# A change to a kernel

A Trainium2 kernel in raw Bass for eight cores. Each change is traced through the code before it is run; then its result is given, and at the end why.

## The inputs

From the reference program:

~~~python
D_MODEL = 1024
BATCH = 16
SEQ = 2048
DEPTH = 1
MEM_LEN = 256
D_S5 = D_MODEL // 2
D_LRU = D_MODEL - D_S5
S5_GROUP = 16
S5_GROUPS = D_S5 // S5_GROUP
S5_STATE = 64
LRU_HEADS = 8
LRU_HEAD_DIM = D_LRU // LRU_HEADS
CONV_WIDTH = 4
LRU_C = 8.0
D_FF = 4 * D_MODEL
CA_HEADS = 4
CA_HEAD_DIM = D_MODEL // CA_HEADS
D_IN = D_S5 + 2 * D_LRU
ALPHA = (2 * DEPTH) ** 0.25
BETA = (8 * DEPTH) ** -0.25
LN_EPS = 1e-5
RMS_EPS = 1e-6
def setup_inputs(seed: int = 0) -> dict:
    key = jax.random.key(seed)
    ks = iter(jax.random.split(key, 48))
    nrm = lambda shape, s: s * jax.random.normal(next(ks), shape, jnp.float32)
    L = DEPTH
    x = jax.random.normal(next(ks), (BATCH, SEQ, D_MODEL), jnp.float32)
    mem = jax.random.normal(next(ks), (BATCH, MEM_LEN, D_MODEL), jnp.float32)
    n = jnp.arange(S5_STATE, dtype=jnp.float32)
    s5_a_re = -0.5 + nrm((L, S5_GROUPS, S5_STATE), 0.01)
    s5_a_im = jnp.pi * n + nrm((L, S5_GROUPS, S5_STATE), 0.01)
    s5_log_dt = jax.random.uniform(next(ks), (L, S5_GROUPS), jnp.float32,
                                   math.log(1e-3), math.log(1e-1))
    u_a = jax.random.uniform(next(ks), (L, D_LRU), jnp.float32, 0.9, 0.999)
    a0 = u_a ** (1.0 / LRU_C)
    lru_lambda = jnp.log(a0) - jnp.log1p(-a0)
    return {
        "x": x,
        "mem": mem,
        "ln_in_g": 1.0 + nrm((D_MODEL,), 0.02),
        "ln_in_b": nrm((D_MODEL,), 0.02),
        "w_in": nrm((L, D_MODEL, D_IN), D_MODEL ** -0.5),
        "s5_a_re": s5_a_re,
        "s5_a_im": s5_a_im,
        "s5_log_dt": s5_log_dt,
        "s5_b_re": nrm((L, S5_GROUPS, S5_STATE, S5_GROUP), (2.0 * S5_GROUP) ** -0.5),
        "s5_b_im": nrm((L, S5_GROUPS, S5_STATE, S5_GROUP), (2.0 * S5_GROUP) ** -0.5),
        "s5_c_re": nrm((L, S5_GROUPS, S5_GROUP, S5_STATE), (2.0 * S5_STATE) ** -0.5),
        "s5_c_im": nrm((L, S5_GROUPS, S5_GROUP, S5_STATE), (2.0 * S5_STATE) ** -0.5),
        "s5_d": nrm((L, S5_GROUPS, S5_GROUP), 1.0),
        "s5_w_glu": nrm((L, D_S5, D_S5), D_S5 ** -0.5),
        "s5_b_glu": nrm((L, D_S5), 0.02),
        "conv_w": nrm((L, CONV_WIDTH, D_LRU), CONV_WIDTH ** -0.5),
        "conv_b": nrm((L, D_LRU), 0.02),
        "lru_w_a": nrm((L, LRU_HEADS, LRU_HEAD_DIM, LRU_HEAD_DIM), LRU_HEAD_DIM ** -0.5),
        "lru_b_a": nrm((L, LRU_HEADS, LRU_HEAD_DIM), 0.02),
        "lru_w_x": nrm((L, LRU_HEADS, LRU_HEAD_DIM, LRU_HEAD_DIM), LRU_HEAD_DIM ** -0.5),
        "lru_b_x": nrm((L, LRU_HEADS, LRU_HEAD_DIM), 0.02),
        "lru_lambda": lru_lambda,
        "g_s5": 1.0 + nrm((L, D_S5), 0.02),
        "g_lru": 1.0 + nrm((L, D_LRU), 0.02),
        "w_mix_out": nrm((L, D_MODEL, D_MODEL), BETA * D_MODEL ** -0.5),
        "ln1_g": 1.0 + nrm((L, D_MODEL), 0.02),
        "ln1_b": nrm((L, D_MODEL), 0.02),
        "mem_ln_g": 1.0 + nrm((L, D_MODEL), 0.02),
        "mem_ln_b": nrm((L, D_MODEL), 0.02),
        "w_q": nrm((L, D_MODEL, D_MODEL), D_MODEL ** -0.5),
        "w_k": nrm((L, D_MODEL, D_MODEL), D_MODEL ** -0.5),
        "w_v": nrm((L, D_MODEL, D_MODEL), BETA * D_MODEL ** -0.5),
        "w_o": nrm((L, D_MODEL, D_MODEL), BETA * D_MODEL ** -0.5),
        "ln2_g": 1.0 + nrm((L, D_MODEL), 0.02),
        "ln2_b": nrm((L, D_MODEL), 0.02),
        "w_ff1": nrm((L, D_MODEL, D_FF), BETA * D_MODEL ** -0.5),
        "w_ff2": nrm((L, D_FF, D_MODEL), BETA * D_FF ** -0.5),
        "ln3_g": 1.0 + nrm((L, D_MODEL), 0.02),
        "ln3_b": nrm((L, D_MODEL), 0.02),
    }
~~~

## The kernel

This version passes the check below. Parts that the changes do not touch are left out, as marked.

~~~python
import math
import numpy as np
import concourse.bass as bass
import concourse.mybir as mybir
from concourse.bass_utils import run_bass_kernel_spmd
F32 = mybir.dt.float32
BF16 = mybir.dt.bfloat16
AF = mybir.ActivationFunctionType
ALU = mybir.AluOpType
NCORES = 8
D = 1024
SEQ = 2048
NTOK = 4096
# ... lines 14 to 16 left out
LN_EPS = 1e-5
RMS_EPS = 1e-6
NT = 512
NCH = NTOK // NT
PI = math.pi
VC = {}
# ... lines 23 to 65 left out
class Count:
# ... lines 67 to 69 left out
    def mark(self, ins):
        self.value += 1
        ins.then_inc(self.sem, 1)
        return self.sem, self.value
# ... lines 74 to 81 left out
def build_program():
    nc = bass.Bass("TRN2", target_bir_lowering=False)
    PE, ACT, DVE, POOL, SP = nc.tensor, nc.scalar, nc.vector, nc.gpsimd, nc.sync
    S = Sems(nc)
# ... lines 86 to 98 left out
    for name, n in [("in", 3), ("k", 2), ("v", 2), ("glu", 1), ("mix", 2), ("q", 2), ("o", 2), ("ff1a", 4), ("ff2a", 4),
                    ("ff1b", 4), ("ff2b", 4)]:
        cols = 2048 if name == "glu" else 4096
        W32[name] = din("w_" + name, [n, 128, cols])
        WBF[name] = nc.dram_tensor("bf_" + name, [n, 128, cols], BF16).ap()
    outT = nc.dram_tensor("outT", [D, NTOK], F32, kind="ExternalOutput").ap()
    xT_v = xT.rearrange("(kt p) n -> p kt n", p=128)
    memT_v = memT.rearrange("(kt p) n -> p kt n", p=128)
    outT_v = outT.rearrange("(kt p) n -> p kt n", p=128)
# ... lines 108 to 111 left out
    bank = [nc.alloc_psum_tensor(f"bank{i}", [128, 512], F32) for i in range(8)]
    ar = Arena(nc, nc.sbuf_base + 31 - (nc.sbuf_base + 31) % 32)
    vecs = ar.new("vecs", [128, NV], F32)
    ones_ln = ar.new("ones_ln", [128, 128], BF16)
# ... lines 116 to 147 left out
    VV = ar.new("VV", [128, 2, D], BF16)
    at_r = ar.at
    R = [ar.new(f"R{i}", [128, 8, NT], F32) for i in range(2)]
    ba = ar.new("ba", [128, 8, NT], BF16)
    bb = ar.new("bb", [128, 8, NT], BF16)
    E = ar.new("E", [128, 4, NT], BF16)
    at_xm = ar.at
    x_mean = ar.new("x_mean", [128, NT], F32)
    x_t = ar.new("x_t", [128, NT], F32)
    h2b = ar.new("h2b", [128, 8, NT], BF16)
    ffb = ar.new("ffb", [128, 16, NT], BF16)
# ... lines 159 to 162 left out
    y_mean = ar.new("y_mean", [128, NT], F32)
    y_t = ar.new("y_t", [128, NT], F32)
# ... lines 165 to 167 left out
    yxb = ar.new("yxb", [128, 4, NT], BF16)
    ar.at = at_xm
    P = [ar.new(f"P{i}", [128, 4, MEM], BF16) for i in range(2)]
    ar.at = at_ysq
    ysq = ar.new("ysq", [128, 8, NT], BF16)
# ... lines 173 to 182 left out
    NX = [(xt, n_xb, UG, hb)] + [(R[1], xb1, sq1, hb1)] + [(xt, n_xb, UG, hb)] * (NCH - 2)
    U = UG[:, 0:4]
# ... lines 185 to 249 left out
    def vc(name, i):
        c = VC[name] + i
        return vecs[:, c:c + 1]
    def periods(f, x, y, z, each):
        live = {"f": f, "x": (step for n in range(NCH) for step in x(n)),
                "y": (step for n in range(NCH) for step in y(n)), "z": (step for n in range(NCH) for step in z(n))}
        for s in FIRST + [s for s in SCHED if s != "z"] + 5 * SCHED + LAST:
            assert next(live[s], "end") != "end", s
            each()
        for s in "fxyz":
            assert next(live[s], "end") == "end", s
    def mixers(f):
        return (step for n in range(1, NCH) for step in f(n))
    def prologue(f, ahead):
        for i, _ in enumerate(f(0)):
            yield i + 1
            if i + 1 in AHEAD:
# ... lines 267 to 272 stand in the diff
    BX = Banks(bank[3:6])
    BY = Banks(bank[0:3])
    def claim(banks, key, sem, value):
        i = banks.n % len(banks.banks)
        banks.n += 1
        if banks.free[i] is not None:
            PE.wait_ge(*banks.free[i])
        banks.free[i] = (S[sem], value)
        banks.table[key] = banks.banks[i]
        return banks.banks[i]
# ... lines 283 to 287 left out
    def landing(kind):
        which = ("cast" if kind == "cast" else "ring") + str(len(landed) % 4)
        loads[which] = loads.get(which, 0) + 1
        landed.append((S[which], 16 * loads[which]))
    def ring_take(name, k, sem, value):
        n = len(tiles)
        if name in ("b", "c"):
            tiles.append(((sc_b if name == "b" else sc_c)[k], name, None, (S[sem], value)))
        elif name in ("k", "v"):
            tiles.append((W32[name][k], "cast", None, (S[sem], value)))
        elif (name, k) in kept:
            tiles.append((WBF[name][k], kept[name, k], None, (S[sem], value)))
        else:
            kept[name, k] = n
            tiles.append((W32[name][k], "cast", WBF[name][k], (S[sem], value)))
        landing(tiles[n][1])
        PE.wait_ge(*landed[n])
# ... lines 305 to 318 stand in the diff
        for step in prologue(pe_f, ahead):
            if step == 13:
                pe_setup_in()
                pe_setup_lags()
            elif step == 18:
                pe_setup_shifts()
            elif step == 25:
                bm = claim(BX, "mm", "m_mean", 2)
                bq = claim(BX, "mq", "m_var", 1)
                stats("m_", 0, bm, bq, m_xb, 1, m_sq, 2)
            elif 34 <= step < 50:
# ... lines 330 to 332 left out
    def pe_setup_in():
        PE.wait_ge(S["d_ident"], 16)
        PE.wait_ge(S["su_G"], 4)
        for q in range(16):
            b = claim(BY, ("T", q), "su_T", q + 1)
            for half in range(2):
                for ri in range(2):
                    c0 = 256 * half + 128 * ri
                    ins = PE.transpose(b[:, c0:c0 + 128], Gall[:, ri, q, half].rearrange("p a b -> p (a b)"), ident[:])
            ins.then_inc(S["su_tr"], 1)
    def pe_setup_lags():
        PE.wait_ge(S["su_F0"], 1)
        for i in range(2):
            b = claim(BY, ("Z", i), "su_zd", i + 1)
            for q8 in range(8):
                q = 8 * i + q8
                for half in range(2):
                    c0 = 64 * q8 + 32 * half
                    for ri in range(2):
                        ins = PE.matmul(b[:, c0:c0 + 32], Gall[:, ri, q, half].rearrange("p a b -> p (a b)"),
                                        F0[:, ri, q, :], start=ri == 0, stop=ri == 1)
            ins.then_inc(S["su_zp"], 1)
    def pe_setup_shifts():
        PE.wait_ge(S["consts"], 3)
        PE.wait_ge(S["su_zd"], 2)
        for j in range(4):
            for i in range(3):
                b = claim(BY, ("W", j, i), "su_w", 3 * j + i + 1)
                for to in range(4):
                    up = (96, 96, 128)[i] - 32 * to
                    ins = PE.matmul(b[:].rearrange("p (q s) -> p q s", q=4)[:, :, 32 * to:32 * to + 32], wide[:, up:up + 128],
                                    Zs[:, 4 * j:4 * j + 4, (1, 0, 0)[i], :], start=True, stop=True)
                ins.then_inc(S["su_wp"], 1)
    kv_w = [None]
    def pe_memory(g):
# ... lines 368 to 372 left out
        for kt in range(8):
            if g < 8:
                w = kv_w[0][:].rearrange("p (g kt c) -> p g kt c", g=4, kt=8)
                ins = PE.matmul(b[:], w[:, g % 4, kt, :], memb[:, kt, :], start=kt == 0, stop=kt == 7)
            else:
                w = kv_w[0][:].rearrange("p (kt c) -> p kt c", kt=8)
                ins = PE.matmul(b[:], memb[:, kt, g % 4 * 128:g % 4 * 128 + 128], w[:, kt, :], start=kt == 0, stop=kt == 7)
        ins.then_inc(S["kv_mm"], 1)
    def pe_linear(banks, key, name, rhs, mm, ev, n0):
        for m in range(W32[name].shape[0] * 4):
# ... lines 383 to 385 left out
            for kt in range(8):
                ins = PE.matmul(b[:], w[:, m % 4, kt, :], rhs(kt), start=kt == 0, stop=kt == 7)
# ... lines 388 to 390 left out
    def pe_states_in(n, j, w):
        b = claim(BF, ("B", n, j), "st_ab", 4 * n + j + 1)
        for kq in range(4):
            for ri in range(2):
                for half in range(2):
                    c0 = 256 * ri + 64 * kq
                    ins = PE.matmul(b[:, c0:c0 + 64], w[:, 4 * (j % 2) + kq, half, ri, :],
                                    U4[:, j, kq, 64 * half:64 * half + 64], start=half == 0, stop=half == 1)
        ins.then_inc(S["st_ps"], 1)
    def pe_states_out(n, j):
# ... lines 401 to 412 left out
        for kq in range(4):
            for half in range(2):
# ... lines 415 to 418 left out
                for ri in range(2):
                    ins = PE.matmul(o, wf[:, kq, half, ri, :], Hprev[:, j, ri, kq, :], start=False, stop=ri == 1)
# ... lines 421 to 426 left out
    def pe_glu(n, w, m0):
        for m in (m0, m0 + 1):
            b = claim(BF, ("g", n, m), "sg", 4 * n + m + 1)
            for kt in range(4):
                ins = PE.matmul(b[:], w[:, kt, m * 128:(m + 1) * 128], U[:, kt, :], start=kt == 0, stop=kt == 3)
# ... lines 432 to 439 left out
    def pe_rms(f, n, sq4):
        b = claim(BF, (f, n), f + "var", n + 1)
        PE.wait_ge(S[f + "sq"], n + 1)
        for t in range(4):
            ins = PE.matmul(b[:], ones_rms[:], sq4[:, t, :], start=t == 0, stop=t == 3)
        ins.then_inc(S[f + "ps"], 1)
    def pe_f(n):
        x, xb, sq, h = NX[n]
# ... lines 448 to 451 left out
        bm = claim(norm_banks(n), ("nm", n), "n_mean", 2 * (n + 1))
        bq = claim(norm_banks(n), ("nq", n), "n_var", n + 1)
        stats("n_", n, bm, bq, xb, n + 1, sq, 2 * (n + 1))
        yield
        for _ in range(4):
# ... lines 457 to 493 left out
        for _ in range(4):
# ... lines 495 to 515 left out
    def pe_scores(n, hd):
        PE.wait_ge(S["q_ev"], 8 * n + 2 * hd + 2)
        for i in range(2):
            b = claim(BX, ("s", n, hd, i), "ex", 16 * n + 4 * hd + 2 * i + 2)
            for tb in (2 * i, 2 * i + 1):
                for kk in range(2):
                    ins = PE.matmul(b[:, 256 * (tb % 2):256 * (tb % 2) + 256], bb[:, 2 * hd + kk, tb * 128:(tb + 1) * 128],
                                    KT[:, 2 * hd + kk, :], start=kk == 0, stop=kk == 1)
            ins.then_inc(S["sc"], 1)
    def pe_probs(n, hd):
# ... lines 526 to 528 left out
        for mt in range(2):
            b = claim(BX, ("t", n, hd, mt), "pt", 8 * n + 2 * hd + mt + 1)
            for tb in range(4):
                ins = PE.matmul(b[:, tb * 128:(tb + 1) * 128], P[hd % 2][:, tb, mt * 128:(mt + 1) * 128], ident_b[:],
                                start=True, stop=True)
            ins.then_inc(S["tr"], 1)
    def pe_x_stats(k):
        bm = claim(BX, ("xm", k), "x_mean", 2 * k + 2)
        bq = claim(BX, ("xq", k), "x_var", k + 1)
        stats("x_", k, bm, bq, E, 4 * (k + 1), bb, 4 * (k + 1))
    def pe_x(n):
# ... lines 540 to 546 left out
        for _ in range(4):
            yield
        PE.wait_ge(S["x_aff"], 16 * n + 8)
        yield from pe_linear(BX, ("q", n), "q", lambda kt: ba[:, kt, :], "q_mm", "q_ev", 8 * n)
# ... lines 551 to 553 left out
        for hd in range(4):
# ... lines 555 to 559 left out
            for dt in range(2):
                b = claim(BX, ("av", n, hd, dt), "attn", 8 * n + 2 * hd + dt + 1)
                for mt in range(2):
                    ins = PE.matmul(b[:], VV[:, mt, (2 * hd + dt) * 128:(2 * hd + dt + 1) * 128], E[:, 2 * (hd % 2) + mt, :],
                                    start=mt == 0, stop=mt == 1)
                ins.then_inc(S["av"], 1)
            yield
        PE.wait_ge(S["attn"], 8 * (n + 1))
        yield from pe_linear(BX, ("o", n), "o", lambda kt: ba[:, kt, :], "o_mm", "o_ev", 8 * n)
        pe_x_stats(2 * n + 1)
        yield
        for _ in range(4):
            yield
    def pe_y(n):
        for hf in range(2):
            if hf == 0:
# ... lines 576 to 581 stand in the diff
                    w = ring_take("ff2" + "ab"[hf], m // 2, "ff2_mm", u + 2)[:].rearrange("p (g kt c) -> p g kt c", g=2, kt=16)
                if m == 0:
                    PE.wait_ge(S["ffb"], 32 * n + 16 * (hf + 1))
                b = claim(BY, ("f2", n, hf, m), "ff2_ev", u + 1)
                for kt in range(16):
                    ins = PE.matmul(b[:], w[:, m % 2, kt, :], ffb[:, kt, :], start=kt == 0, stop=kt == 15)
                ins.then_inc(S["ff2_mm"], 1)
                yield
        bm = claim(BY, ("ym", n), "y_mean", 2 * (n + 1))
# ... lines 591 to 596 stand in the diff
    at = {}
    dve_own = Count(S["dve_own"])
    act_own = Count(S["act_own"])
    def dve_program():
        _k = [0]
        def sm():
# ... lines 603 to 605 left out
        DVE.memset(ones_ln[:], 1.0 / 1024.0)
# ... lines 607 to 619 left out
        ts(ang[:, 1], ang[:, 0], PI / 2, ALU.add)
        c(DVE.tensor_copy(red, ang))
        for k in range(6):
            ts(tmp2, ang, (2 * k + 1) * PI, ALU.is_gt, -2.0 * PI, ALU.mult)
            tt(red, red, tmp2, ALU.add)
        at["n_red"] = nn[0]
        ahead = mixers(dve_f)
        for step in prologue(dve_f, ahead):
# ... lines 628 to 637 left out
            elif step == 23:
                DVE.wait_ge(S["d_memt"], 16)
                DVE.tensor_tensor(out=m_xb[:], in0=memt[:, 0:8:2, :], in1=memt[:, 1:8:2, :], op=ALU.add).then_inc(S["m_xb"], 1)
# ... lines 641 to 647 left out
    def c(ins):
        ins.then_inc(S["su"], 1)
# ... lines 650 to 652 left out
        c(DVE.tensor_tensor(out=out, in0=a, in1=b, op=op))
# ... lines 654 to 659 left out
        DVE.tensor_tensor(out=ta, in0=xr, in1=yr, op=ALU.mult)
        tt(tb, xi, yi, ALU.mult)
        tt(dr, ta, tb, ALU.subtract)
        DVE.tensor_tensor(out=ta, in0=xr, in1=yi, op=ALU.mult)
# ... lines 664 to 669 left out
    def dve_setup_powers():
# ... lines 671 to 692 left out
        c(DVE.reciprocal(out=den, in_=den))
# ... lines 694 to 707 left out
        DVE.tensor_scalar(out=halves[:, 0, :], in0=vecs[:, VC["b_a"]:VC["b_a"] + 4], scalar1=0.5, scalar2=None, op0=ALU.mult)
        DVE.tensor_scalar(out=halves[:, 1, :], in0=vecs[:, VC["b_x"]:VC["b_x"] + 4], scalar1=0.5, scalar2=None, op0=ALU.mult)
        DVE.tensor_scalar(out=halves[:, 2, :], in0=vecs[:, VC["b_glu"]:VC["b_glu"] + 4], scalar1=0.5, scalar2=None,
                          op0=ALU.mult).then_inc(S["consts"], 1)
        DVE.wait_ge(S["su_act"], 6)
        DVE.tensor_scalar(out=halves[:, 3, :], in0=halves[:, 3, :], scalar1=1.0, scalar2=None, op0=ALU.add).then_inc(S["su_cn"], 1)
    def dve_setup_lags():
# ... lines 715 to 717 left out
        DVE.tensor_tensor(out=T1[:], in0=br, in1=xr, op=ALU.mult)
        tt(T2[:], bi, xi, ALU.mult)
        DVE.tensor_tensor(out=T1[:], in0=T1[:], in1=T2[:], op=ALU.subtract).then_inc(S["su_g"], 1)
        DVE.tensor_tensor(out=T3[:], in0=br, in1=xi, op=ALU.mult)
        DVE.wait_ge(S["su_g"], 2)
        tt(T2[:], bi, xr, ALU.mult)
        DVE.tensor_tensor(out=T3[:], in0=T3[:], in1=T2[:], op=ALU.add).then_inc(S["su_g"], 1)
    def dve_setup_out():
# ... lines 726 to 728 left out
        DVE.tensor_scalar(out=halves[:, 3, :], in0=halves[:, 3, :], scalar1=-4.0, scalar2=None, op0=ALU.mult).then_inc(S["su_cn"], 1)
# ... lines 730 to 733 left out
        DVE.tensor_tensor(out=T1[:], in0=cr, in1=xr, op=ALU.mult)
        tt(T2[:], ci, xi, ALU.mult)
        DVE.tensor_tensor(out=T1[:], in0=T1[:], in1=T2[:], op=ALU.add).then_inc(S["su_g"], 1)
        DVE.wait_ge(S["su_G"], 4)
        DVE.tensor_tensor(out=T3[:], in0=ci, in1=xr, op=ALU.mult)
        DVE.wait_ge(S["su_g"], 4)
        tt(T2[:], cr, xi, ALU.mult)
        DVE.tensor_tensor(out=T3[:], in0=T3[:], in1=T2[:], op=ALU.subtract).then_inc(S["su_g"], 1)
    def dve_setup_tables():
# ... lines 743 to 746 left out
        for k in range(6):
            L = 1 << k
            ta, tb = (v[:, i * 512:i * 512 + 16 * L].rearrange("p (q i) -> p q i", i=L) for i in range(2))
            yr, yi = (w[:, :, L - 1:L].to_broadcast([128, 16, L]) for w in (COS, SIN))
            cmul(COS[:, :, L:2 * L], SIN[:, :, L:2 * L], COS[:, :, 0:L], SIN[:, :, 0:L], yr, yi, ta, tb)
        d4 = vecs[96:128, VC["s5_d"]:VC["s5_d"] + 16].unsqueeze(2).to_broadcast([32, 16, 32])
        i4 = ident[96:128, 96:128].unsqueeze(1).to_broadcast([32, 16, 32])
# ... lines 754 to 756 left out
        DVE.tensor_copy(ident_b[:], ident[:]).then_inc(S["consts"], 1)
        tt(DD[96:128], i4, d4, ALU.mult)
    def dve_setup_diagonal():
        for i in range(2):
            DVE.wait_ge(S["su_Z"], i + 1)
# ... lines 762 to 780 stand in the diff
        q = 4 * n + t
        cw = VC["conv_w"] + 4 * t
        DVE.wait_ge(S["l_xc"], q + 1)
        for k in range(3):
            if k:
                DVE.wait_ge(S["l_cv"], 3 * q + k)
            DVE.scalar_tensor_tensor(out=xc[:, t, :], in0=XL[:, t, 1 + k:1 + k + NT], scalar=vecs[:, cw + k:cw + k + 1],
                                     in1=xc[:, t, :], op0=ALU.mult, op1=ALU.add).then_inc(S["l_cv"], 1)
# ... lines 789 to 792 left out
    def dve_states(n, j):
        u = 4 * n + j
        sv = BF["B", n, j][:].rearrange("p (r c) -> p r c", r=2)
        cb = COS[:, 4 * j:4 * j + 4, :].rearrange("p q c -> p (q c)").unsqueeze(1).to_broadcast([128, 2, 256])
        sb = SIN[:, 4 * j:4 * j + 4, :].rearrange("p q c -> p (q c)").unsqueeze(1).to_broadcast([128, 2, 256])
# ... lines 798 to 801 left out
        DVE.tensor_tensor(out=a2, in0=sv, in1=cb, op=ALU.mult)
        DVE.tensor_tensor(out=b2, in0=sv, in1=sb, op=ALU.mult).then_inc(S["st_ab"], 1)
        DVE.wait_ge(S["st_ab"], u + 1)
        DVE.tensor_tensor(out=r2[:, 0, :], in0=a2[:, 0, :], in1=b2[:, 1, :], op=ALU.add)
        DVE.tensor_tensor(out=r2[:, 1, :], in0=a2[:, 1, :], in1=b2[:, 0, :], op=ALU.subtract).then_inc(S["st_r"], 1)
        yield
        DVE.wait_ge(S["st_r"], u + 1)
        for ri in range(2):
            for k in range(4):
                q = 4 * j + k
                DVE.tensor_tensor_scan(out=R_[:, ri, k, :], data0=RHO[:, q:q + 1].to_broadcast([128, 64]), data1=R_[:, ri, k, :],
                                       initial=Hl[:, ri, q:q + 1] if n % 4 else 0.0, op0=ALU.mult,
                                       op1=ALU.add).then_inc(S["st_q"], 1)
# ... lines 815 to 824 left out
        DVE.tensor_tensor(out=a2, in0=r2, in1=cb, op=ALU.mult)
        DVE.tensor_tensor(out=b2, in0=r2, in1=sb, op=ALU.mult).then_inc(S["st_ab2"], 1)
        DVE.wait_ge(S["st_ab2"], u + 1)
        DVE.wait_ge(S["st_h0"], u + 1)
        DVE.tensor_tensor(out=Hprev[:, j, 0, :, 1:64], in0=A_[:, 0, :, 0:63], in1=B_[:, 1, :, 0:63], op=ALU.subtract)
        DVE.tensor_tensor(out=Hprev[:, j, 1, :, 1:64], in0=A_[:, 1, :, 0:63], in1=B_[:, 0, :, 0:63],
                          op=ALU.add).then_inc(S["st_h"], 1)
        DVE.tensor_tensor(out=Hl[:, 0, 4 * j:4 * j + 4], in0=A_[:, 0, :, 63], in1=B_[:, 1, :, 63], op=ALU.subtract)
        DVE.tensor_tensor(out=Hl[:, 1, 4 * j:4 * j + 4], in0=A_[:, 1, :, 63], in1=B_[:, 0, :, 63],
                          op=ALU.add).then_inc(S["st_hl"], 1)
# ... lines 835 to 839 left out
        DVE.scalar_tensor_tensor(out=mu[t % 2][:], in0=aa[t % 2][:], scalar=-1.0, in1=aa[t % 2][:], op0=ALU.mult,
                                 op1=ALU.mult).then_inc(S["l_m1"], 1)
        DVE.wait_ge(S["l_i"], q + 1)
        DVE.scalar_tensor_tensor(out=ig[t % 2][:], in0=ig[t % 2][:], scalar=1.0, in1=xc[:, t, :], op0=ALU.add,
                                 op1=ALU.mult).then_inc(S["l_g1"], 1)
        DVE.wait_ge(S["l_m1"], q + 1)
        DVE.tensor_scalar(out=mu[t % 2][:], in0=mu[t % 2][:], scalar1=1.0, scalar2=1e-18, op0=ALU.add,
                          op1=ALU.max).then_inc(S["l_m2"], 1)
# ... lines 848 to 852 left out
        DVE.tensor_tensor(out=i_[:], in0=i_[:], in1=m_[:], op=ALU.mult).then_inc(S["l_g2"], 1)
# ... lines 854 to 856 left out
        DVE.tensor_tensor_scan(out=m_[:], data0=a_[:], data1=i_[:], initial=hlast[:, t:t + 1] if n % 4 else 0.0,
                               op0=ALU.mult, op1=ALU.add).then_inc(S["l_h"], 1)
        DVE.wait_ge(S["l_h"], q + 1)
        DVE.tensor_tensor(out=l_y32[:, t, :], in0=m_[:], in1=GG[:, t, :], op=ALU.mult).then_inc(S["r_y"], 1)
# ... lines 861 to 868 left out
    def dve_f(n):
        x, xb, sq, h = NX[n]
# ... lines 871 to 876 left out
        DVE.tensor_tensor(out=xb[:, 0:2], in0=x[:, 0:4:2, :], in1=x[:, 1:4:2, :], op=ALU.add)
# ... lines 878 to 880 left out
        DVE.tensor_tensor(out=xb[:, 2:4], in0=x[:, 4:8:2, :], in1=x[:, 5:8:2, :], op=ALU.add).then_inc(S["n_xb"], 1)
# ... lines 882 to 886 left out
        for _ in range(7):
# ... lines 888 to 921 left out
        DVE.tensor_scalar(out=g_rs[:], in0=BF["g_", n][:], scalar1=4.0 * RMS_EPS, scalar2=None, op0=ALU.add).then_inc(S["g_var"], 1)
# ... lines 923 to 943 left out
        DVE.tensor_scalar(out=l_rs[:], in0=BF["r_", n][:], scalar1=RMS_EPS, scalar2=None, op0=ALU.add).then_inc(S["r_var"], 1)
# ... lines 945 to 951 left out
    def dve_residual(n, key, mm, ev, h):
        r = R[n % 2]
        for m in range(8):
            DVE.wait_ge(S[mm], 8 * n + m + 1)
            DVE.wait_ge(S[h], 8 * n + m + 1)
            DVE.scalar_tensor_tensor(out=r[:, m, :], in0=r[:, m, :], scalar=ALPHA, in1=BX[key, n, m][:], op0=ALU.mult,
                                     op1=ALU.add).then_inc(S[ev], 1)
            if m % 2:
                DVE.wait_ge(S[ev], 8 * n + m + 1)
                DVE.tensor_tensor(out=E[:, m // 2, :], in0=r[:, m - 1, :], in1=r[:, m, :], op=ALU.add).then_inc(S["x_xb"], 1)
# ... lines 962 to 969 left out
    def dve_weights(n, hd):
        DVE.wait_ge(S["ex"], 16 * n + 4 * hd + 4)
        DVE.wait_ge(*dve_own.mark(DVE.reciprocal(out=s_rec[:, hd % 2, :], in_=s_sum[:, hd % 2, :])))
# ... lines 973 to 975 left out
    def dve_x(n):
# ... lines 977 to 982 left out
        yield from dve_residual(n, "mix", "mix_mm", "mix_ev", "h0")
# ... lines 984 to 986 left out
        yield from dve_norm("x_", 2 * n, BX["xq", 2 * n], r, x_mean, x_t)
        for _ in range(4):
# ... lines 989 to 1000 left out
        yield from dve_residual(n, "o", "o_mm", "o_ev", "h1")
# ... lines 1002 to 1004 left out
        yield from dve_norm("x_", 2 * n + 1, BX["xq", 2 * n + 1], r, x_mean, x_t)
    def dve_y(n):
        r = R[n % 2]
        for hf in range(2):
            for m in range(16):
                u = 32 * n + 16 * hf + m
                DVE.wait_ge(S["relu"], u + 1)
                if m == 0 and (n or hf):
                    DVE.wait_ge(S["ff2_mm"], 16 * n + 8 * hf)
# ... lines 1014 to 1019 stand in the diff
                DVE.wait_ge(S["ff2_mm"], u + 1)
                if hf == 0:
                    DVE.wait_ge(S["h2"], 8 * n + m + 1)
                    DVE.scalar_tensor_tensor(out=r[:, m, :], in0=r[:, m, :], scalar=ALPHA, in1=b[:], op0=ALU.mult,
                                             op1=ALU.add).then_inc(S["ff2_ev"], 1)
                else:
                    DVE.wait_ge(S["ff2_ev"], 16 * n + m + 1)
                    DVE.tensor_tensor(out=r[:, m, :], in0=r[:, m, :], in1=b[:], op=ALU.add).then_inc(S["ff2_ev"], 1)
                    if m % 2:
                        DVE.wait_ge(S["ff2_ev"], u + 1)
                        if m == 1:
                            DVE.wait_ge(S["ffb"], 32 * (n + 1))
                        DVE.tensor_tensor(out=yxb[:, m // 2, :], in0=r[:, m - 1, :], in1=r[:, m, :],
# ... lines 1033 to 1042 stand in the diff
        cn = halves[:, 3, :]
        ACT.wait_ge(S["d_sl"], 16)
        ACT.activation(at["dt"], sl[:, 2, :], AF.Exp).then_inc(S["su_act"], 1)
        ACT.wait_ge(S["su"], at["n_are"])
        ACT.activation(at["mag"], at["are"], AF.Exp).then_inc(S["su_act"], 1)
        ACT.activation(RHO[:], at["are"], AF.Exp, scale=8.0).then_inc(S["su_act"], 1)
        ACT.activation(at["irho"], at["are"], AF.Exp, scale=-8.0).then_inc(S["su_act"], 1)
# ... lines 1050 to 1054 left out
        ACT.activation(cn, lamv, AF.Exp, scale=-1.0).then_inc(S["su_act"], 1)
        ahead = mixers(act_f)
        for step in prologue(act_f, ahead):
            if step == 2:
                act_zero(W4F[:].rearrange("p q h r s -> p (q h r s)"), 8192)
            elif step == 3:
                act_setup_powers()
            elif step == 7:
                ACT.wait_ge(S["su_cn"], 1)
                ACT.activation(cn, cn, AF.Ln).then_inc(S["su_act"], 1)
            elif step == 9:
                act_setup_lags(0)
            elif step == 11:
                act_setup_lags(1)
            elif step == 13:
                for q in range(16):
                    ACT.wait_ge(S["su_tr"], q + 1)
                    ACT.activation(W4B[:, q].rearrange("p a b c -> p (a b c)"), BY["T", q][:], AF.Copy).then_inc(S["su_T"], 1)
            elif step == 14:
                act_setup_out()
            elif step == 16:
                for i in range(2):
                    ACT.wait_ge(S["su_zp"], i + 1)
                    ACT.activation(Zs[:, 8 * i:8 * i + 8].rearrange("p a b c -> p (a b c)"), BY["Z", i][:],
                                   AF.Copy).then_inc(S["su_Z"], 1)
            elif step == 18:
                for j in range(4):
                    for i in range(3):
                        ACT.wait_ge(S["su_wp"], 3 * j + i + 1)
                        ACT.activation(W4K[:, 4 * j:4 * j + 4, i, :], BY["W", j, i][:].rearrange("p (q s) -> p q s", q=4),
                                       AF.Copy).then_inc(S["su_w"], 1)
            elif step == 23:
# ... lines 1087 to 1089 left out
                for h in range(2):
                    ACT.activation(m_sq[:, 4 * h:4 * h + 4, :], memt[:, 4 * h:4 * h + 4, :], AF.Square).then_inc(S["m_sq"], 1)
# ... lines 1092 to 1095 left out
            elif step == 31:
                ACT.wait_ge(S["c_ps"], 4)
                ACT.wait_ge(S["d_scc"], 128)
                act_affine("m_", 0, 0, memb, memt, "mem_g", "mem_b")
            elif step == 33:
                act_affine("m_", 0, 1, memb, memt, "mem_g", "mem_b")
            elif step >= 35:
                act_memory(step - 35)
        periods(ahead, act_x, act_y, act_z, lambda: None)
    def act_zero(out, n):
        ACT.activation(out, zero[:].to_broadcast([128, n]), AF.Copy).then_inc(S["su_z"], 1)
    def act_setup_powers():
        ACT.wait_ge(S["su_g"], 1)
        for h in range(2):
            for tl in range(4):
                ACT.activation(LA[:, :, :, 4 * h + tl], LP[:, :, :, 7 - 2 * tl - h], AF.Copy).then_inc(S["su_act"], 1)
    def act_setup_lags(ri):
        ACT.wait_ge(S["su_z"], 1)
        ACT.wait_ge(S["su_g"], ri + 2)
        for g in range(2):
            rows = slice(64 * g, 64 * g + 64)
            ACT.activation(Gall[rows, ri].rearrange("p q h t c -> p (q h t) c")[:, :, 16 * g:16 * g + 16],
                           (T1, T3)[ri][rows].rearrange("p q t c -> p (q t) c"), AF.Copy).then_inc(S["su_G"], 1)
    def act_setup_out():
        ACT.wait_ge(S["su_z"], 2)
        for ri, t in ((0, T1), (1, T3)):
            ACT.wait_ge(S["su_g"], ri + 4)
            for g in range(2):
                rows = slice(64 * g, 64 * g + 64)
                ACT.activation(W4F[rows, :, :, ri, :].rearrange("p q h (t c) -> p (q h) t c", t=4)[:, :, :, 16 * g:16 * g + 16],
                               t[rows].rearrange("p q (h t) c -> p (q h) t c", h=2), AF.Copy).then_inc(S["su_G"], 1)
    def act_memory(g):
        ACT.wait_ge(S["kv_mm"], g + 1)
        if g < 8:
            ACT.activation(KTm[:, :, g, :], BX["kv", g][:].rearrange("p (s c) -> p s c", s=2), AF.Copy).then_inc(S["kv_ev"], 1)
# ... lines 1131 to 1151 stand in the diff
            ACT.activation(xc[:, t, :], XL[:, t, 4:4 + NT], AF.Identity, bias=vc("conv_b", t),
                           scale=vecs[:, VC["conv_w"] + 4 * t + 3:VC["conv_w"] + 4 * t + 4]).then_inc(S["l_xc"], 1)
    def act_gates(n, k):
        if n == 0 and k == 0:
            ACT.wait_ge(S["su_cn"], 2)
        for t in (2 * k, 2 * k + 1):
# ... lines 1158 to 1163 left out
            ACT.activation(aa[t % 2][:], BF["lr", n, t][:], AF.Tanh, bias=halves[:, 0, t:t + 1], scale=0.5).then_inc(S["l_r"], 1)
            ACT.wait_ge(S["l_pi"], q + 1)
            ACT.activation(ig[t % 2][:], BF["li", n, t][:], AF.Tanh, bias=halves[:, 1, t:t + 1], scale=0.5).then_inc(S["l_i"], 1)
    def act_decay(n, k):
        for t in (2 * k, 2 * k + 1):
            ACT.wait_ge(S["l_r"], 4 * n + t + 1)
            ACT.activation(aa[t % 2][:], aa[t % 2][:], AF.Exp, bias=halves[:, 3, t:t + 1],
                           scale=halves[:, 3, t:t + 1]).then_inc(S["l_a"], 1)
    def act_factor(n, k):
        for t in (2 * k, 2 * k + 1):
            ACT.wait_ge(S["l_m2"], 4 * n + t + 1)
            ACT.activation(mu[t % 2][:], mu[t % 2][:], AF.Ln, scale=0.25).then_inc(S["l_ml"], 1)
        for t in (2 * k, 2 * k + 1):
            ACT.wait_ge(S["l_ml"], 4 * n + t + 1)
            ACT.activation(mu[t % 2][:], mu[t % 2][:], AF.Exp, scale=0.5).then_inc(S["l_mu"], 1)
    def act_glu(n, m0):
        for m in (m0, m0 + 1):
# ... lines 1181 to 1187 left out
            ACT.activation(sg[m % 2][:], BF["g", n, m][:], AF.Tanh, bias=halves[:, 2, m:m + 1], scale=0.5).then_inc(S["sg"], 1)
    def act_rms_square(f, n, y, sq4):
        ACT.wait_ge(S[f + "y"], 4 * (n + 1))
        ACT.activation(sq4, y[:], AF.Square).then_inc(S[f + "sq"], 1)
# ... lines 1192 to 1194 left out
    def act_f(n):
        x, xb, sq, hn = NX[n]
# ... lines 1197 to 1199 left out
        for h in range(2):
# ... lines 1201 to 1204 left out
            ACT.activation(sq[:, 4 * h:4 * h + 4, :], x[:, 4 * h:4 * h + 4, :], AF.Square).then_inc(S["n_sq"], 1)
# ... lines 1206 to 1243 left out
        for _ in range(10):
# ... lines 1245 to 1302 left out
    def act_exp(n, hd):
        if hd >= 2:
            ACT.wait_ge(S["tr"], 8 * n + 2 * hd - 2)
        for tb in range(4):
            ACT.wait_ge(S["mx"], 8 * n + 2 * hd + tb // 2 + 1)
            ACT.activation(P[hd % 2][:, tb, :], BX["s", n, hd, tb // 2][:, 256 * (tb % 2):256 * (tb % 2) + 256], AF.Exp,
                           bias=s_max[:, hd % 2, tb:tb + 1], accum_out=s_sum[:, hd % 2, tb:tb + 1]).then_inc(S["ex"], 1)
    def act_x(n):
# ... lines 1311 to 1317 left out
        for m in range(8):
            ACT.wait_ge(S["q_mm"], 8 * n + m + 1)
            ACT.activation(bb[:, m, :], BX["q", n, m][:], AF.Copy, scale=0.0625).then_inc(S["q_ev"], 1)
# ... lines 1321 to 1324 left out
        for hd in range(4):
            for mt in range(2):
# ... lines 1327 to 1330 left out
                ACT.activation(E[:, 2 * (hd % 2) + mt, :], BX["t", n, hd, mt][:], AF.Copy).then_inc(S["pt"], 1)
# ... lines 1332 to 1334 left out
            for dt in range(2):
                ACT.wait_ge(S["av"], 8 * n + 2 * hd + dt + 1)
                ACT.activation(ba[:, 2 * hd + dt, :], BX["av", n, hd, dt][:], AF.Copy).then_inc(S["attn"], 1)
            yield
        yield from act_square_pairs(n, "o_ev")
        if n:
            ACT.wait_ge(S["ff1_mm"], 32 * n)
        yield from act_x_norm(n, 2 * n + 1, h2b, "ln2_g", "ln2_b")
    def act_y(n):
        r = R[n % 2]
        for hf in range(2):
            for m in range(16):
                u = 32 * n + 16 * hf + m
                ACT.wait_ge(S["ff1_mm"], u + 1)
                if m == 0 and hf == 0 and n:
                    ACT.wait_ge(S["y_pm"], n)
                if u > 1:
                    ACT.wait_ge(S["ffb"], u - 1)
# ... lines 1353 to 1358 stand in the diff
                        ACT.wait_ge(S["y_nrm"], 2 * n)
                    ACT.wait_ge(S["ff2_ev"], 16 * n + 8 + m + 1)
                    ACT.activation(ysq[:, m - 1:m + 1, :], r[:, m - 1:m + 1, :], AF.Square).then_inc(S["y_sq"], 1)
# ... lines 1362 to 1369 stand in the diff
        yield
        yield
        act_affine("y_", n, 1, r, r, "ln3_g", "ln3_b")
        yield
        yield
    fills = {"pool": 0, "sp": 0, "keep": 0, "step": {"pool": 0, "sp": 0}}
# ... lines 1376 to 1391 left out
    def pool_program():
        def first(n):
# ... lines 1394 to 1398 left out
        for n in range(4):
            first(n)
# ... lines 1401 to 1412 left out
        for _ in range(9):
# ... lines 1414 to 1421 left out
        for _ in range(21):
# ... lines 1423 to 1428 left out
        for _ in range(20):
# ... lines 1430 to 1432 left out
        for kt in range(8):
# ... lines 1434 to 1443 left out
        for _ in range(10):
            yield
        pool_affine(n, "x_aff", 16 * n, "ln1_g", "ln1_b", "h1")
        for _ in range(21):
# ... lines 1448 to 1451 left out
        for _ in range(33):
            yield
    def pool_z(n):
        for _ in range(5):
# ... lines 1456 to 1478 left out
    def sp_program():
        SP.dma_start(out=sl[:], in_=s5sl_d).then_inc(S["d_sl"], 16)
        SP.dma_start(out=bsl[:], in_=bsl_d).then_inc(S["d_bsl"], 16)
        SP.dma_start(out=vecs[:], in_=vecs_d).then_inc(S["d_vecs"], 16)
        SP.dma_start(out=csl[:], in_=csl_d).then_inc(S["d_csl"], 16)
        sp_input(0, 0)
        sp_input(0, 1)
        SP.dma_start(out=ident[:], in_=ident_d).then_inc(S["d_ident"], 16)
        SP.dma_start(out=F0[:], in_=cpad_d).then_inc(S["d_cpad"], 16)
        fills["sp"] = 4
        ahead = mixers(sp_f)
        for step in prologue(sp_f, ahead):
# ... lines 1491 to 1494 left out
            elif step == 16:
                SP.wait_ge(S["su_zp"], 2)
                SP.dma_start(out=R[1][:], in_=xT_v[:, :, NT:2 * NT]).then_inc(S["d_x1"], 16)
            elif step == 17:
                sp_setup_lags()
            elif step == 36:
                SP.wait_ge(S["m_aff"], 8)
                sp_reload(0)
            elif step == 50:
                SP.wait_ge(S["kv_ev"], 16)
                for s in range(2):
                    SP.dma_start(out=sc_kv[s][:, 0:2048], in_=KTm[:, s].rearrange("p a b -> p (a b)")).then_inc(S["d_kvs"], 16)
                    SP.dma_start(out=sc_kv[s][:, 2048:4096], in_=VVm[:, s].rearrange("p a b -> p (a b)")).then_inc(S["d_kvs"], 16)
                SP.wait_ge(S["d_kvs"], 64)
                SP.wait_ge(S["d_scb"], 32)
# ... lines 1510 to 1517 stand in the diff
        for j in range(4):
            SP.dma_start(out=sc_c[j][:, 0:2048],
                         in_=W4F[:, 4 * j:4 * j + 4].rearrange("p a b c d -> p (a b c d)")).then_inc(S["d_scc"], 16)
            SP.dma_start(out=sc_c[j][:, 2048:3584],
                         in_=W4K[:, 4 * j:4 * j + 4].rearrange("p a b c -> p (a b c)")).then_inc(S["d_scc"], 16)
    def sp_input(n, h):
        SP.dma_start(out=xt[:, 4 * h:4 * h + 4, :], in_=xT_v[:, 4 * h:4 * h + 4, n * NT:(n + 1) * NT]).then_inc(S[f"d_xt{h}"], 16)
    def sp_f(n):
        for _ in range(7):
# ... lines 1527 to 1530 left out
        for _ in range(37):
            yield
        if 1 < n + 1 < NCH:
            SP.wait_ge(S["l_g1"], 4 * (n + 1))
            sp_input(n + 1, 0)
        for _ in range(5):
            yield
        if 1 < n + 1 < NCH:
# ... lines 1539 to 1541 left out
    def sp_reload(n):
        SP.wait_ge(S["d_zs"], zs(n))
        for h in range(2):
            if n >= 2:
                SP.wait_ge(S[f"d_out{h}"], 16 * (n - 1))
            SP.dma_start(out=R[n % 2][:, 4 * h:4 * h + 4, :].rearrange("p a b -> p (a b)"),
                         in_=sc_z[n % 2][:, 2048 * h:2048 * h + 2048]).then_inc(S[f"d_zl{h}"], 16)
    def sp_x(n):
# ... lines 1550 to 1552 left out
            else:
                SP.wait_ge(S["in_mm"], 24)
            SP.dma_start(out=KT[:].rearrange("p a b -> p (a b)"), in_=sc_kv[n // 4][:, 0:2048]).then_inc(S["d_kv"], 16)
            SP.dma_start(out=VV[:].rearrange("p a b -> p (a b)"), in_=sc_kv[n // 4][:, 2048:4096]).then_inc(S["d_kv"], 16)
        if n > 1:
            sp_reload(n)
# ... lines 1559 to 1579 stand in the diff
    for n, tile in enumerate(tiles):
        row = list(kept_before[-1])
        row[n % 4] += tile[1] == "cast" and tile[2] is not None
        kept_before.append(row)
    dve_program()
    act_program()
# ... lines 1586 to 1671 left out
~~~

## The check

Each version is built for the chip and then run in the instruction-level simulator with its race detector on. The run must end, and the outputs must be finite and agree with the reference within bounds. A version can fail by a data race, a semaphore race, a deadlock, NaN or inf, wrong values, a read of memory that it has not written, or a refusal by the build. The simulator fills memory that was never written with NaN and refuses most reads of bytes that still belong to an earlier tile.

## Change 1, to the kernel above

~~~diff
--- before.py
+++ after.py
@@ -267,6 +267,8 @@
                 next(ahead)
     def zs(n):
         return 16 * (n + 1 if n < 1 else n)
+    def y_halves(i):
+        return i // 4, i % 4, slice(i // 4 * NT // 2, (i // 4 + 1) * NT // 2)
     def norm_banks(n):
         return BX if n == 1 else BF
     BF = Banks(bank[6:8])
@@ -305,14 +307,15 @@
         return ring[n % 4]
     def pe_used():
         used.append(len(tiles))
-    def stats(f, k, bm, bq, xb, nxb, sq, nsq):
+    def stats(f, k, bm, bq, xb, nxb, sq, nsq, cols=slice(0, NT)):
+        w = cols.stop - cols.start
         PE.wait_ge(S[f + "xb"], nxb)
         for i in range(4):
-            ins = PE.matmul(bm[:], ones_ln[:], xb[:, i, :], start=i == 0, stop=i == 3)
+            ins = PE.matmul(bm[:, 0:w], ones_ln[:], xb[:, i, cols], start=i == 0, stop=i == 3)
         ins.then_inc(S[f + "pm"], 1)
         PE.wait_ge(S[f + "sq"], nsq)
         for i in range(8):
-            ins = PE.matmul(bq[:], ones_ln[:], sq[:, i, :], start=i == 0, stop=i == 7)
+            ins = PE.matmul(bq[:, 0:w], ones_ln[:], sq[:, i, cols], start=i == 0, stop=i == 7)
         ins.then_inc(S[f + "pq"], 1)
     def pe_program():
         ahead = mixers(pe_f)
@@ -576,6 +579,9 @@
                 PE.wait_ge(S["x_aff"], 16 * n + 16)
             yield from pe_linear(BY, ("f1", n, hf), "ff1" + "ab"[hf], lambda kt: h2b[:, kt, :], "ff1_mm", "relu",
                                  32 * n + 16 * hf)
+            if hf == 1 and n == NCH - 1:
+                yield from pe_y_last()
+                return
             for m in range(8):
                 u = 16 * n + 8 * hf + m
                 if m % 2 == 0:
@@ -591,6 +597,29 @@
         bq = claim(BY, ("yq", n), "y_var", n + 1)
         stats("y_", n, bm, bq, yxb, 4 * (n + 1), ysq, 4 * (n + 1))
         yield
+    def pe_y_last():
+        n = NCH - 1
+        PE.wait_ge(S["ffb"], 32 * n + 32)
+        ws = []
+        for i in range(8):
+            th, p, cols = y_halves(i)
+            if i == 5:
+                pe_y_stats(0)
+            if th == 0:
+                ws.append(ring_take("ff2b", p, "ff2_mm", 16 * n + 16 + 2 * p + 2)[:].rearrange("p (g kt c) -> p g kt c", g=2, kt=16))
+            for m in (2 * p, 2 * p + 1):
+                b = claim(BY, ("f2", n, 1, m, th), "ff2_ev", 16 * n + 8 + 8 * th + m + 1)
+                for kt in range(16):
+                    ins = PE.matmul(b[:, 0:NT // 2], ws[p][:, m % 2, kt, :], ffb[:, kt, cols], start=kt == 0, stop=kt == 15)
+                ins.then_inc(S["ff2_mm"], 1)
+            yield
+        pe_y_stats(1)
+        yield
+    def pe_y_stats(th):
+        k = NCH - 1 + th
+        bm = claim(BY, ("ym", k), "y_mean", 2 * (k + 1))
+        bq = claim(BY, ("yq", k), "y_var", k + 1)
+        stats("y_", k, bm, bq, yxb, 4 * (k + 1), ysq, 4 * (k + 1), y_halves(4 * th)[2])
     def pe_z(n):
         for _ in range(5):
             yield
@@ -762,19 +791,20 @@
             zb = BY["Z", i][96:128, :].rearrange("p (q h c) -> p q h c", q=8, h=2)
             DVE.tensor_tensor(out=Zs[96:128, 8 * i:8 * i + 8, 1, :], in0=zb[:, :, 1, :], in1=DD[96:128, 8 * i:8 * i + 8, :],
                               op=ALU.add).then_inc(S["su_zd"], 1)
-    def dve_norm(f, k, bq, r, mean, t):
+    def dve_norm(f, k, bq, r, mean, t, cols=slice(0, NT)):
         DVE.wait_ge(S[f + "mean"], 2 * k + 2)
         DVE.wait_ge(S[f + "pq"], k + 1)
-        DVE.scalar_tensor_tensor(out=t[:], in0=bq[:], scalar=LN_EPS, in1=t[:], op0=ALU.add,
+        w = cols.stop - cols.start
+        DVE.scalar_tensor_tensor(out=t[:, cols], in0=bq[:, 0:w], scalar=LN_EPS, in1=t[:, cols], op0=ALU.add,
                                  op1=ALU.subtract).then_inc(S[f + "var"], 1)
         for h in range(2):
-            rh = r[:, 4 * h:4 * h + 4, :]
-            centred = dve_own.mark(DVE.tensor_tensor(out=rh, in0=rh, in1=mean[:].unsqueeze(1).to_broadcast([128, 4, NT]),
+            rh = r[:, 4 * h:4 * h + 4, cols]
+            centred = dve_own.mark(DVE.tensor_tensor(out=rh, in0=rh, in1=mean[:, cols].unsqueeze(1).to_broadcast([128, 4, w]),
                                                      op=ALU.subtract))
             yield
             DVE.wait_ge(S[f + "rstd"], k + 1)
             DVE.wait_ge(*centred)
-            DVE.tensor_tensor(out=rh, in0=rh, in1=t[:].unsqueeze(1).to_broadcast([128, 4, NT]),
+            DVE.tensor_tensor(out=rh, in0=rh, in1=t[:, cols].unsqueeze(1).to_broadcast([128, 4, w]),
                               op=ALU.mult).then_inc(S[f + "nrm"], 1)
             yield
     def dve_conv(n, t):
@@ -1014,6 +1044,9 @@
                 DVE.tensor_tensor(out=ffb[:, m, :], in0=rl[m % 2][:], in1=rl[m % 2][:], op=ALU.mult).then_inc(S["ffb"], 1)
                 if m % 2:
                     yield
+            if hf == 1 and n == NCH - 1:
+                yield from dve_y_last()
+                return
             for m in range(8):
                 u = 16 * n + 8 * hf + m
                 b = BY["f2", n, hf, m]
@@ -1033,10 +1066,44 @@
                                           op=ALU.add).then_inc(S["y_xb"], 1)
                 yield
         yield
+    def dve_y_last():
+        n = NCH - 1
+        r = R[n % 2]
+        norm = None
+        for i in range(8):
+            th, p, cols = y_halves(i)
+            if i == 7:
+                next(norm)
+                next(norm)
+            for m in (2 * p, 2 * p + 1):
+                u = 16 * n + 8 + 8 * th + m
+                DVE.wait_ge(S["ff2_mm"], u + 1)
+                DVE.wait_ge(S["ff2_ev"], 16 * n + m + 1)
+                DVE.tensor_tensor(out=r[:, m, cols], in0=r[:, m, cols], in1=BY["f2", n, 1, m, th][:, 0:NT // 2],
+                                  op=ALU.add).then_inc(S["ff2_ev"], 1)
+            DVE.wait_ge(S["ff2_ev"], u + 1)
+            if i == 0:
+                DVE.wait_ge(S["ffb"], 32 * (n + 1))
+            DVE.tensor_tensor(out=yxb[:, p, cols], in0=r[:, 2 * p, cols], in1=r[:, 2 * p + 1, cols],
+                              op=ALU.add).then_inc(S["y_xb"], 1)
+            if i == 6:
+                norm = dve_y_norm(0)
+                next(norm)
+            yield
+        next(norm)
+        yield
+    def dve_y_norm(th):
+        k = NCH - 1 + th
+        DVE.wait_ge(S["y_sq"], 4 * (k + 1))
+        DVE.wait_ge(S["y_xb"], 4 * (k + 1))
+        return dve_norm("y_", k, BY["yq", k], R[(NCH - 1) % 2], y_mean, y_t, y_halves(4 * th)[2])
     def dve_z(n):
-        DVE.wait_ge(S["y_sq"], 4 * (n + 1))
-        DVE.wait_ge(S["y_xb"], 4 * (n + 1))
-        yield from dve_norm("y_", n, BY["yq", n], R[n % 2], y_mean, y_t)
+        if n == NCH - 1:
+            yield from dve_y_norm(1)
+        else:
+            DVE.wait_ge(S["y_sq"], 4 * (n + 1))
+            DVE.wait_ge(S["y_xb"], 4 * (n + 1))
+            yield from dve_norm("y_", n, BY["yq", n], R[n % 2], y_mean, y_t)
         yield
     def act_program():
         lamv = vecs[:, VC["lam"]:VC["lam"] + 4]
@@ -1131,21 +1198,22 @@
         else:
             hc, t = divmod(g - 8, 4)
             ACT.activation(VVm[:, t // 2, t % 2, hc * 512:hc * 512 + 512], BX["kv", g][:], AF.Copy).then_inc(S["kv_ev"], 1)
-    def act_mean(f, k, bm, mean, t):
+    def act_mean(f, k, bm, mean, t, cols=slice(0, NT)):
         ACT.wait_ge(S[f + "pm"], k + 1)
         if mean is y_mean:
             ACT.wait_ge(S["y_pq"], k + 1)
-        ACT.activation(mean[:], bm[:], AF.Copy).then_inc(S[f + "mean"], 1)
+        w = cols.stop - cols.start
+        ACT.activation(mean[:, cols], bm[:, 0:w], AF.Copy).then_inc(S[f + "mean"], 1)
         ACT.wait_ge(S[f + "pq"], k + 1)
-        ACT.activation(t[:], bm[:], AF.Square).then_inc(S[f + "mean"], 1)
-    def act_rstd(f, k, t):
+        ACT.activation(t[:, cols], bm[:, 0:w], AF.Square).then_inc(S[f + "mean"], 1)
+    def act_rstd(f, k, t, cols=slice(0, NT)):
         ACT.wait_ge(S[f + "var"], k + 1)
-        ACT.wait_ge(*act_own.mark(ACT.activation(t[:], t[:], AF.Ln)))
-        ACT.activation(t[:], t[:], AF.Exp, scale=-0.5).then_inc(S[f + "rstd"], 1)
-    def act_affine(f, k, h, dst, r, gname, bname):
+        ACT.wait_ge(*act_own.mark(ACT.activation(t[:, cols], t[:, cols], AF.Ln)))
+        ACT.activation(t[:, cols], t[:, cols], AF.Exp, scale=-0.5).then_inc(S[f + "rstd"], 1)
+    def act_affine(f, k, h, dst, r, gname, bname, cols=slice(0, NT)):
         ACT.wait_ge(S[f + "nrm"], 2 * k + h + 1)
         for kt in range(4 * h, 4 * h + 4):
-            ACT.activation(dst[:, kt, :], r[:, kt, :], AF.Identity, bias=vc(bname, kt),
+            ACT.activation(dst[:, kt, cols], r[:, kt, cols], AF.Identity, bias=vc(bname, kt),
                            scale=vc(gname, kt)).then_inc(S[f + "aff"], 1)
     def act_taps(n, k):
         for t in (2 * k, 2 * k + 1):
@@ -1353,6 +1421,9 @@
                 ACT.activation(rl[m % 2][:], BY["f1", n, hf, m][:], AF.Relu).then_inc(S["relu"], 1)
                 if m % 2:
                     yield
+            if hf == 1 and n == NCH - 1:
+                yield from act_y_last()
+                return
             for m in range(8):
                 if hf == 1 and m % 2:
                     if m == 1 and n:
@@ -1362,8 +1433,36 @@
                 yield
         act_mean("y_", n, BY["ym", n], y_mean, y_t)
         yield
+    def act_y_last():
+        n = NCH - 1
+        r = R[n % 2]
+        ACT.wait_ge(S["y_nrm"], 2 * n)
+        first = y_halves(0)[2]
+        for i in range(8):
+            th, p, cols = y_halves(i)
+            if i == 6:
+                act_rstd("y_", n, y_t, first)
+            ACT.wait_ge(S["ff2_ev"], 16 * n + 8 + 8 * th + 2 * p + 2)
+            ACT.activation(ysq[:, 2 * p:2 * p + 2, cols], r[:, 2 * p:2 * p + 2, cols], AF.Square).then_inc(S["y_sq"], 1)
+            if i == 5:
+                act_mean("y_", n, BY["ym", n], y_mean, y_t, first)
+            elif i == 7:
+                act_affine("y_", n, 0, r, r, "ln3_g", "ln3_b", first)
+            yield
+        act_mean("y_", n + 1, BY["ym", n + 1], y_mean, y_t, y_halves(4)[2])
+        act_affine("y_", n, 1, r, r, "ln3_g", "ln3_b", first)
+        yield
     def act_z(n):
         r = R[n % 2]
+        if n == NCH - 1:
+            second = y_halves(4)[2]
+            act_rstd("y_", n + 1, y_t, second)
+            yield
+            for h in range(2):
+                act_affine("y_", n + 1, h, r, r, "ln3_g", "ln3_b", second)
+                yield
+                yield
+            return
         act_rstd("y_", n, y_t)
         yield
         act_affine("y_", n, 0, r, r, "ln3_g", "ln3_b")
@@ -1510,8 +1609,8 @@
                 SP.wait_ge(S["d_scc"], 128)
             sp_top_up()
         periods(ahead, sp_x, sp_y, sp_z, sp_top_up)
-        SP.wait_ge(S["d_out0"], 16 * NCH)
-        SP.wait_ge(S["d_out1"], 16 * NCH)
+        SP.wait_ge(S["d_out0"], 16 * (NCH + 1))
+        SP.wait_ge(S["d_out1"], 16 * (NCH + 1))
     def sp_setup_lags():
         SP.wait_ge(S["su_G"], 8)
         SP.wait_ge(S["su_w"], 12)
@@ -1559,21 +1658,26 @@
         for _ in range(32):
             yield
     def sp_y(n):
-        for _ in range(33):
-            yield
-    def sp_out(n, h):
-        SP.wait_ge(S["y_aff"], 8 * n + 4 * h + 4)
+        for _ in range(32):
+            yield
         if n == NCH - 1:
-            SP.wait_ge(S[f"d_out{h}"], 16 * n)
-        SP.dma_start(out=outT_v[:, 4 * h:4 * h + 4, n * NT:(n + 1) * NT],
-                     in_=R[n % 2][:, 4 * h:4 * h + 4, :]).then_inc(S[f"d_out{h}"], 16)
+            sp_out(n, 0, n, y_halves(0)[2])
+            sp_out(n, 1, n, y_halves(0)[2])
+        yield
+    def sp_out(n, h, k, cols):
+        SP.wait_ge(S["y_aff"], 8 * k + 4 * h + 4)
+        if k >= NCH - 1:
+            SP.wait_ge(S[f"d_out{h}"], 16 * k)
+        SP.dma_start(out=outT_v[:, 4 * h:4 * h + 4, n * NT + cols.start:n * NT + cols.stop],
+                     in_=R[n % 2][:, 4 * h:4 * h + 4, cols]).then_inc(S[f"d_out{h}"], 16)
     def sp_z(n):
-        yield
-        yield
-        sp_out(n, 0)
-        yield
-        yield
-        sp_out(n, 1)
+        k, cols = (n + 1, y_halves(4)[2]) if n == NCH - 1 else (n, slice(0, NT))
+        yield
+        yield
+        sp_out(n, 0, k, cols)
+        yield
+        yield
+        sp_out(n, 1, k, cols)
         yield
     pe_program()
     kept_before = [[0, 0, 0, 0]]
~~~

### Trace

1. Hunks in order.
 - `y_halves(i)`: gives half th, pair p and a column slice of 256.
 - `stats`: gains `cols`; bm and bq are written in `[:, 0:w]`.
 - `pe_y`: for n = 7, hf = 1 it leaves to `pe_y_last`.
 - `pe_y_last` and `pe_y_stats`: new; BY banks, ring tiles "ff2b", semaphores ff2_mm, y_pm, y_pq.
 - `dve_norm`: `cols`.
 - `dve_y`, `dve_y_last`, `dve_y_norm`, `dve_z`: R[1], yxb, ff2_ev, y_xb, y_var, y_nrm by halves.
 - `act_mean`, `act_rstd`, `act_affine`: `cols`.
 - `act_y`, `act_y_last`, `act_z`: ysq, y_mean, y_t by halves; y_sq, y_rstd, y_aff.
 - SP: final waits for d_out rise to 16 * 9; `sp_y` issues two output DMAs; `sp_out` takes k and cols.

2. `y_halves`. i = 0 gives (0, 0, 0:256); i = 3 gives (0, 3, 0:256); i = 4 gives (1, 0, 256:512); i = 7 gives (1, 3, 256:512). `i // 4 * NT // 2` evaluates left to right as 0 or 256. Sound.

3. Does the default `cols` alter older calls? With slice(0, 512), w = 512 and every operand equals the old one. x_, n_ and m_ callers keep their meaning.

4. Do the step counts of `periods` still match? PE: 8 + 1 yields after the f1 part, as in the old 8 + 1. DVE: 8 + 1. ACT: 8 + 1. `sp_y`: 32 + 1. `act_z`: 1 + 2 * 2 = 5, and `sp_z` has 5. `dve_norm` has four yields; `dve_y_last` calls next once at i = 6, twice at i = 7 and once after the loop, so all four segments are issued. The assertions close.

5. Ring tiles. Four tiles are taken at i = 0..3, and the ring has four slots (`ring[n % 4]`), so they can all be held together. Release values are 16 * 7 + 16 + 2p + 2: 130, 132, 134, 136. ff2_mm stands at 120 after hf = 0, and th = 1, pair p ends at 120 + 8 + 2p + 2, the same numbers. The release follows the tile's second use.

6. ff2_ev counts. After hf = 0 of n = 7 the value is 112 + 8 = 120. `dve_y_last` increments once per (th, m), so i = 3 ends at 128, i = 4 at 130, i = 5 at 132, i = 7 at 136. The claim value `16 * n + 8 + 8 * th + m + 1` agrees: th = 1, m = 3 gives 132. DVE waits `ff2_mm >= u + 1` with u = 16 * 7 + 8 + 8 * th + m, also 132 for that tile.

7. First trips of the new path. PE at i = 0 waits ffb >= 256, takes tile 0, claims two banks, and writes `b[:, 0:256]`. DVE waits ff2_mm 121, adds into r[:, 0, 0:256], and does likewise for m = 1. It waits ff2_ev 122 before the yxb sum, and waits ffb 256 at i = 0. ACT waits ff2_ev 122, then squares the pair into ysq. Writers and readers of the same columns are ordered by those semaphores. A half of a bank is a legal single-bank output, with `start` and `stop` over 16 kt. The Trainium skill's PSUM page says a first matmul clears has_written bits for the whole bank; only one group is open in each bank, so no other group loses its bits.

8. `pe_y_stats(0)`, issued when i = 5 begins, before that trip's matmuls. It waits y_xb >= 32 and y_sq >= 32. n = 0..6 supplied 28 each, and i = 0..3 supply four more. Those trips need only PE work already issued, so both waits are met. The th = 1 writes into yxb and ysq touch columns 256:512, disjoint from what stats reads.

9. Bank rotation at i = 5. `BY = Banks(bank[0:3])`, and `claim` picks `banks.n % len(banks.banks)`, hence three slots. Let the ym claim have number N. There is no yield between it and the end of the trip's matmuls, so the claims are:
 - N: ("ym", 7), release (y_mean, 16)
 - N + 1: ("yq", 7), release (y_var, 8)
 - N + 2: f2 m = 2, th = 1, release (ff2_ev, 131)
 - N + 3: f2 m = 3, th = 1, same slot as N.
 Claim N + 2 waits for claim N - 1, which is i = 4, m = 1, released at ff2_ev 130; DVE provides it. Claim N + 3 makes PE execute `PE.wait_ge(*banks.free[i])`, that is y_mean >= 16, before the m = 3 matmuls.

10. Who raises y_mean to 16? Question: can ACT do that without PE's m = 3? The blocks n = 0..6 each called `act_mean("y_", ...)` once, two increments each, so y_mean is 14. The increments to 15 and 16 come from `act_mean` in `act_y_last`, under `if i == 5`. In that trip the preceding instruction on ACT is
 `ACT.wait_ge(S["ff2_ev"], 16 * n + 8 + 8 * th + 2 * p + 2)`
 with th = 1, p = 1: 112 + 8 + 8 + 2 + 2 = 132. ACT runs its stream in program order, so `act_mean` cannot pass that wait.

11. Who raises ff2_ev to 132? Only DVE's addition for m = 3, th = 1, preceded by ff2_mm >= 132. ff2_mm reaches 131 with m = 2, and 132 only with PE's m = 3 matmul. That matmul stands behind the y_mean wait of step 9. The ring is closed: PE waits for ACT's y_mean 16, ACT waits for DVE's ff2_ev 132, DVE waits for PE's ff2_mm 132.

12. Could another order break the ring? All three waits lie on separate in-order streams at fixed values, so scheduling cannot change them. Could the y_mean total be higher beforehand? The printed calls are one per n, and the value 2 * (n + 1) used by each earlier claim and by `dve_norm` confirms two per block. A higher total would also free the bank early. It stays at 14.

13. Remaining places. y_mean and y_t are written by column half; `dve_norm` for k = 7 would wait y_mean 16, y_pq 8, and y_var would reach 8, then 9. `act_affine` at k = 7 would wait y_nrm 15 and 16, then 17 and 18 at k = 8. y_aff would be 60 and 64 for the first half, 68 and 72 for the second, matching `8 * k + 4 * h + 4`. The d_out waits at k = 7 and 8 are 112 and 128 per half, and the final 144 = 16 * 9 matches. These counts close, but none of these instructions is reached past the stall.

14. Earlier faults? Through i = 4 the accesses carry waits (steps 7 and 8). Left-out lines hide the aliasing of yxb, ysq and rl, but the corresponding waits on ffb 256 and y_nrm 14 remain before the first yxb and ysq writes. No race is shown ahead of the stall.

15. Weighing. The three-way ring at i = 5 in the last block is certain on every schedule: with three BY banks, the statistics banks are held while the second f2 claim needs one of them, and the release is placed after an ACT wait on that very claim's result. No competing fault comes before it. The forecast is a hang.

Verdict before the run: it deadlocks (chance of passing: 3 in 100).

### Result

The version deadlocked.

~~~text
DeadlockException: Deadlock detected!
simulate(): machine quiescent with 4 timeline(s) still parked — deadlock:
  Core 0: DVE waits for PE, PE waits for ACT, ACT waits for DVE.
  Core 0: DVE is stuck at I-16022 (EventSemaphore, just before kernel.py:1082): ff2_mm (Sem184) is 131 and must be >= 132. PE I-11483 (Matmult, kernel.py:613) would add 1, but comes 16 instructions after I-11467, where PE is stuck; 4 more instructions would add to it.
  Core 0: PE is stuck at I-11467 (EventSemaphore, just before kernel.py:613): y_mean (Sem187) is 14 and must be >= 16. ACT I-19372 (Activation, kernel.py:1206) would add 1, but comes 4 instructions after I-19368, where ACT is stuck; 3 more instructions would add to it.
  Core 0: ACT is stuck at I-19368 (EventSemaphore, just before kernel.py:1446): ff2_ev (Sem186) is 131 and must be >= 132. DVE I-16024 (TensorTensor, kernel.py:1082) would add 1, but comes 2 instructions after I-16022, where DVE is stuck; 4 more instructions would add to it.
  Core 0: SP is stuck at I-20785 (EventSemaphore, just before kernel.py:1671): y_aff (Sem244) is 56 and must be >= 60. ACT I-19384 (Activation, kernel.py:1216) would add 1, but comes 16 instructions after I-19368, where ACT is stuck; 15 more instructions would add to it.
~~~

## Why change 1 failed

Another version passed the same check. Against the failing version (the hunks that bear on the fault; 2 others are left out):

~~~diff
--- before.py
+++ after.py
@@ -1072,8 +1072,7 @@
         norm = None
         for i in range(8):
             th, p, cols = y_halves(i)
-            if i == 7:
-                next(norm)
+            if i > 5:
                 next(norm)
             for m in (2 * p, 2 * p + 1):
                 u = 16 * n + 8 + 8 * th + m
@@ -1086,7 +1085,7 @@
                 DVE.wait_ge(S["ffb"], 32 * (n + 1))
             DVE.tensor_tensor(out=yxb[:, p, cols], in0=r[:, 2 * p, cols], in1=r[:, 2 * p + 1, cols],
                               op=ALU.add).then_inc(S["y_xb"], 1)
-            if i == 6:
+            if i == 5:
                 norm = dve_y_norm(0)
                 next(norm)
             yield
@@ -1440,23 +1439,23 @@
         first = y_halves(0)[2]
         for i in range(8):
             th, p, cols = y_halves(i)
-            if i == 6:
-                act_rstd("y_", n, y_t, first)
+            if i == 5:
+                act_mean("y_", n, BY["ym", n], x_mean, x_t, first)
+            elif i == 6:
+                act_rstd("y_", n, x_t, first)
             ACT.wait_ge(S["ff2_ev"], 16 * n + 8 + 8 * th + 2 * p + 2)
             ACT.activation(ysq[:, 2 * p:2 * p + 2, cols], r[:, 2 * p:2 * p + 2, cols], AF.Square).then_inc(S["y_sq"], 1)
-            if i == 5:
-                act_mean("y_", n, BY["ym", n], y_mean, y_t, first)
-            elif i == 7:
+            if i == 7:
                 act_affine("y_", n, 0, r, r, "ln3_g", "ln3_b", first)
             yield
-        act_mean("y_", n + 1, BY["ym", n + 1], y_mean, y_t, y_halves(4)[2])
+        act_mean("y_", n + 1, BY["ym", n + 1], x_mean, x_t, y_halves(4)[2])
         act_affine("y_", n, 1, r, r, "ln3_g", "ln3_b", first)
         yield
     def act_z(n):
         r = R[n % 2]
         if n == NCH - 1:
             second = y_halves(4)[2]
-            act_rstd("y_", n + 1, y_t, second)
+            act_rstd("y_", n + 1, x_t, second)
             yield
             for h in range(2):
                 act_affine("y_", n + 1, h, r, r, "ln3_g", "ln3_b", second)
~~~

The rule comes from the code: `claim` makes PE wait for the release of the bank it reuses, and BY has three banks. In the last block (n = 7), PE at i = 5 calls `pe_y_stats(0)`, which claims two banks; PE then claims one for m = 2. The m = 3 claim falls on the ("ym", 7) bank, released by y_mean 16.

ACT raises y_mean from 14 only in `act_mean` under `if i == 5`, placed behind its wait for ff2_ev 112 + 8 + 8 + 2 + 2 = 132. DVE gives that 132 only after ff2_mm 132, which is the m = 3 product behind PE's wait. The message shows this ring: 131, 14, 131. SP at y_aff 56 is a follower.

The old kernel claimed these banks after the whole ff2 loop.

The repair moves `act_mean` ahead of the ff2_ev wait, a cure. A second ring stood behind: claim m = 4 waits for y_var 8, which DVE issued only after its i = 6 additions needing that product. `if i == 5:` in `dve_y_last` removes it (not run by itself).

A chip would hang too: the hang page names unsatisfiable semaphore waits as a cause.

The trace in hindsight. The forecast was right. Steps 9 to 11 decided it: three BY banks, the m = 3 claim on the ("ym", 7) slot, and the waits y_mean 16, ff2_ev 132, ff2_mm 132, all as the message prints them; step 12's total of 14 is confirmed. The Square into ysq stands between step 10's wait and `act_mean`. Step 13 counted the waits past the stall without ordering them against the bank claims, and step 14 looked only ahead of the stall, so the later ring through y_var 8 at m = 4 went unnamed; the passing version lacks it. Step 14 left the aliasing of ysq to left-out lines. The `if mean is y_mean` wait on y_pq makes an overlap of y_mean with ysq likely, and the passing version uses x_mean and x_t; not run.

To carry over. When claims for a reduction are moved into the middle of a loop over a small rotating set of PSUM banks, list the next claims of each slot and check that the releasing instruction on the other engine stands ahead of every wait on the product those claims feed.
